# A change to a kernel

A Trainium2 kernel in Tile. Each change is traced through the code before it is run; then its result is given, and at the end why.

## The inputs

From the reference program:

~~~python
D_MODEL = 1024
BATCH = 1
SEQ = 512
DEPTH = 2
DEC_BATCH = 8
DEC_SEQ = 8
PAST_LEN = 4096
PAGE_SIZE = 128
N_MIXERS = 2
N_SSM_LAYERS = (DEPTH + 1) // 2
N_CONV_LAYERS = DEPTH // 2
GROUP_SIZE = 16
N_GROUPS = D_MODEL // GROUP_SIZE
P_STATE = 64
D_CONV = D_MODEL
CONV_W = 3
D_FF = 4 * D_MODEL
EPS = 1e-6
DT_MIN = 1e-3
DT_MAX = 1e-1
kernel_name = "s5_shortconv_macaron_decode_step"
~~~

The reference program's inputs, by name, type and shape:

~~~text
x_prompt: float32 [1, 512, 1024]
x_sample: float32 [8, 8, 1024]
state_ssm_re: float32 [1, 8, 64, 64]
state_ssm_im: float32 [1, 8, 64, 64]
cache_conv: float32 [1, 8, 2, 1024]
norm_g: float32 [2, 3, 1024]
final_norm_g: float32 [1024]
ffn_w_gate_up: float32 [2, 2, 1024, 8192]
ffn_w_down: float32 [2, 2, 4096, 1024]
ssm_lam_re: float32 [1, 64, 64]
ssm_lam_im: float32 [1, 64, 64]
ssm_log_dt: float32 [1, 64]
ssm_b_re: float32 [1, 64, 64, 16]
ssm_b_im: float32 [1, 64, 64, 16]
ssm_c_re: float32 [1, 64, 16, 64]
ssm_c_im: float32 [1, 64, 16, 64]
ssm_d: float32 [1, 1024]
ssm_w_glu: float32 [1, 1024, 2048]
conv_w_in: float32 [1, 1024, 3072]
conv_w: float32 [1, 3, 1024]
conv_w_out: float32 [1, 1024, 1024]
~~~

## The kernel

This version passes the check below. Parts that the changes do not touch are left out, as marked.

~~~python
from contextlib import ExitStack
import concourse.bass as bass
import concourse.tile as tile
from concourse import mybir
from concourse.masks import make_identity
from concourse._compat import with_exitstack
F32 = mybir.dt.float32
F32R = mybir.dt.float32r
I32 = mybir.dt.int32
AF = mybir.ActivationFunctionType
ALU = mybir.AluOpType
MUL, ADD, SUB = ALU.mult, ALU.add, ALU.subtract
P = 128
D = 1024
NT = 8
FF = 4096
TC = 8
NS = 8
NK = 64
W = NS + NK
N = TC * W
NH = N // 2
G = 64
NP = 64
PAIRS = 32
EPS = 1e-6
MAGIC = 12582912.0
@with_exitstack
def trunk_kernel(ctx: ExitStack, tc: tile.TileContext, a, o):
# ... lines 30 to 36 stand in the diff
    stp = ctx.enter_context(tc.tile_pool(name="stp", bufs=1))
    psp = ctx.enter_context(tc.tile_pool(name="psp", bufs=4, space=bass.MemoryType.PSUM))
    dram = ctx.enter_context(tc.tile_pool(name="dram", bufs=1, space=bass.MemoryType.DRAM))
    ctx.enter_context(tc.manual_schedule())
    uid = [0]
    def nm(s):
        uid[0] += 1
        return f"{s}_{uid[0]}"
    def ctile(shape, dt, name):
        return const.tile(shape, dt, name=name, tag=name)
    def act(shape=(P, 2, N), dt=F32R, name="act"):
        return actp.tile(list(shape), dt, name=nm(name), tag="act")
    def tmpt(shape=(P, N), name="tmp"):
        return tmp.tile(list(shape), F32, name=nm(name), tag="tmp")
    def psum():
        return psp.tile([P, 2, 512], F32, name=nm("ps"), tag="ps")
    def h2(t):
        return t.rearrange("p (b n) -> p b n", b=2)
    def raw32(t):
        return t.bitcast(F32)
# ... lines 57 to 77 stand in the diff
    GF, GD, GW = 6, 7, 8
# ... lines 79 to 116 stand in the diff
        return u
    state = {}
    def square_in(i):
        if i == 0:
            state["acc"] = stp.tile([P, N], F32, name=nm("acc"), tag="acc")
            S.activation(state["acc"], x[:, i], AF.Square)
        else:
            t = tmpt(name="sq")
            S.activation(t, x[:, i], AF.Square)
            V.tensor_add(state["acc"], state["acc"], t)
    def scaled_in(i, g):
        t = act(name="xg")
        S.activation(t[:, 0], x[:, i], AF.Copy, scale=g)
# ... lines 130 to 143 stand in the diff
        S.activation(r, v, AF.Ln)
        S.activation(r, r, AF.Exp, scale=-0.5)
        n = tmpt(name="newt")
        V.tensor_mul(n, r, r)
        V.tensor_mul(n, n, v)
        V.tensor_scalar(n, n, -0.5, 1.5, op0=MUL, op1=ADD)
        rs = stp.tile([P, N], F32, name=nm("rstd"), tag="rstd")
        V.tensor_mul(rs, r, n)
        state["rstd"] = rs
    def ffn(l, f, after):
        wgu, wd = a["ffn_w_gate_up"][l, f], a["ffn_w_down"][l, f]
        hs, gates = {}, {}
# ... lines 156 to 158 left out
                V.tensor_mul(h2(t), ps[:, :, :NH], h2(state["rstd"]))
# ... lines 160 to 165 left out
                V.tensor_mul(h2(t), ps[:, :, :NH], h2(state["rstd"]))
# ... lines 167 to 177 left out
            return go
        def gu_pair(d):
            ug = unit(wgu[:, d * P:(d + 2) * P], 8, 2 * P)
            uu = unit(wgu[:, FF + d * P:FF + (d + 2) * P], 8, 2 * P)
            xs = lambda: state["xg"]
            out = []
# ... lines 184 to 191 stand in the diff
            for hf in range(2):
                u = unit(wd[c * 512:(c + 1) * 512, hf * 512:(hf + 1) * 512], 4, 512)
                for s in range(2):
# ... lines 195 to 201 stand in the diff
                steps.extend(down_steps(c - 1))
            steps.extend(gu_pair(4 * c + 2))
# ... lines 204 to 230 stand in the diff
    wt_d = dram.tile([NT, P, 1024], F32, name="wt_d")
    z_d = dram.tile([NT, P, 15, 16], F32, name="z_d")
    pw_d = dram.tile([2, TC, PAIRS, P], F32, name="pw_d")
    bb_d = dram.tile([2, 16, PAIRS, P], F32, name="bb_d")
    u_d = dram.tile([NT, P, N], F32, name="u_d")
    y_d = dram.tile([NT, 8, P, W], F32, name="y_d")
# ... lines 237 to 240 left out
    ts_ = V.tensor_scalar
    stt = V.scalar_tensor_tensor
    def exp_exact(out, z, t1, t2):
        ts_(t1, z, 88.0, -87.0, op0=ALU.min, op1=ALU.max)
        ts_(t2, t1, 1.4426950408889634, MAGIC, op0=MUL, op1=ADD)
# ... lines 246 to 248 left out
        ts_(exi, t2, 127.0, 8388608.0, op0=ADD, op1=MUL)
# ... lines 250 to 252 left out
        stt(out, out, 1.0, exi.bitcast(F32), op0=ADD, op1=MUL)
    def bg_load():
        rows = act([96, P], F32, "lamrows")
        GP.dma_start(rows[0:32], a["ssm_lam_re"][0].rearrange("(t g) p -> t (g p)", g=2))
        GP.dma_start(rows[32:64], a["ssm_lam_im"][0].rearrange("(t g) p -> t (g p)", g=2))
        dl = act([96, 2], F32, "ldt")
        GP.dma_start(dl[64:96], a["ssm_log_dt"][0].rearrange("(t g) -> t g", g=2))
# ... lines 260 to 273 stand in the diff
        state["lr"], state["li"] = par[:, 0], par[:, 1]
        V.tensor_copy(par, ps[:, 0, 0:96].rearrange("p (a t) -> p a t", a=3))
        state["dt"] = sm()
        state["t"] = [sm() for _ in range(6)]
        t = state["t"]
        exp_exact(state["dt"], par[:, 2], t[0], t[1])
    def bg_mag():
# ... lines 281 to 285 left out
    def bg_trig():
        th = state["th"]
        m, r, z, s, c, e = state["t"]
        ts_(m, th, 0.6366197723675814, MAGIC, op0=MUL, op1=ADD)
# ... lines 290 to 297 left out
        stt(s, s, 1.0, r, op0=ADD, op1=MUL)
# ... lines 299 to 302 left out
        ts_(c, c, 1.0, None, op0=ADD)
    def bg_quadrant():
        m, r, z, s, c, e = state["t"]
        ts_(z, m, 0.25, -0.375, op0=MUL, op1=ADD)
        ts_(z, z, MAGIC, None, op0=ADD)
# ... lines 308 to 310 left out
        ts_(q1, m, 1.0, None, op0=ALU.is_equal)
        ts_(ge2, m, 2.0, None, op0=ALU.is_ge)
        ts_(z, m, 2.0, None, op0=ALU.is_equal)
        ts_(od, m, 3.0, None, op0=ALU.is_equal)
# ... lines 315 to 336 left out
    def bg_powers():
# ... lines 338 to 349 left out
    def bg_fcoef():
# ... lines 351 to 372 left out
    def bg_unit_powers():
        er, ei, mg = state["c1"], state["s1"], state["mag"]
        t1, t2 = state["t"][0], state["t"][1]
        for _ in range(3):
# ... lines 377 to 405 left out
    def bg_bbar():
# ... lines 407 to 414 left out
    def bg_bb_out():
        bb = state["bb"]
        for q in range(2):
            ps = psum()
            for u in range(4):
                T.transpose(ps[:, 0, u * P:(u + 1) * P],
                            bb[:, q, u * 8:(u + 1) * 8].rearrange("p t c -> p (t c)"), ident)
            t = tmpt([P, 4, P], "bbT")
# ... lines 423 to 433 stand in the diff
                            rev[:, u * 4:(u + 1) * 4].rearrange("p j t -> p (j t)"), ident)
            t = tmpt([P, 2, P], "pwT")
            S.activation(t.rearrange("p u x -> p (u x)"), ps[:, 0, 0:256], AF.Copy)
            GP.dma_start(pw_d[q].rearrange("(u j) t x -> (j t) u x", u=2), t)
    def bg_ws_load(i):
        def go():
            pr = act([P, 2, 512], F32, "pri")
# ... lines 441 to 450 stand in the diff
    def bg_ws(i):
        def go():
            pr, br = state.pop(("ws", i))
            ws = act([P, 2, 512], F32, "ws")
            t1, t2 = tmpt(name="wst")[:, :512], tmpt(name="wst")[:, :512]
            cmul(ws[:, 0], ws[:, 1], pr[:, 0], pr[:, 1], br[:, 0], br[:, 1], t1, t2)
            GP.dma_start(ws_d[i], ws.rearrange("p a b -> p (a b)"))
        return go
    def bg_c_load():
        c_in = act([P, 2, 4, P], F32, "c_in")
        for q, s in enumerate(("ssm_c_re", "ssm_c_im")):
            v = a[s][0].rearrange("(u t g) c p -> u g t c p", u=4, g=2)
            for u in range(4):
                for g in range(2):
                    GP.dma_start(c_in[:, q, u, g * NP:(g + 1) * NP], v[u, g])
        state["c_in"] = c_in
# ... lines 467 to 473 stand in the diff
        state["cc"] = cc
        for q in range(2):
            ps = psum()
            for u in range(4):
                T.transpose(ps[:, 0, u * P:(u + 1) * P], state["c_in"][:, q, u], ident)
            S.activation(cc[:, q].rearrange("p t c -> p (t c)"), ps[:, 0, :], AF.Copy)
    def bg_q(i):
        def go():
            cc = state["cc"]
            sl = slice(4 * i, 4 * i + 4)
            q = act([P, 2, 4, 16, 9], F32, "q")
            state["q", i] = q
            sh = [P, 4, 16, 9]
            cr, ci = (cc[:, k, sl, :, None].to_broadcast(sh) for k in range(2))
            pr, pi = (t[:, sl, None, :].to_broadcast(sh) for t in (pwr, pwi))
            t1, t2 = (tmpt(name="qt").rearrange("p (t c n) -> p t c n", t=4, c=16) for _ in range(2))
            V.tensor_mul(t1, cr, pr)
            V.tensor_mul(t2, ci, pi)
            V.tensor_sub(q[:, 0], t1, t2)
            V.tensor_mul(t1, cr, pi)
            V.tensor_mul(t2, ci, pr)
            stt(q[:, 1], t1, -1.0, t2, op0=MUL, op1=SUB)
            bd, bb = bdiag[i % 2], state["bb"]
            for g in range(2):
                s = slice(g * NP, (g + 1) * NP)
                S.activation(bd[s, :, :, g], bb[s, :, sl], AF.Copy)
        return go
    def bg_lag(i):
        def go():
            q, bd = state["q", i], bdiag[i % 2]
            wy = act([P, 2, 4, 16, TC], F32, "wy")
            for k in range(2):
# ... lines 506 to 513 stand in the diff
                             start=k == 0, stop=k == 1)
            kk = tmpt([P, TC, 16], "lagk")
            stt(kk[:, 0], dmask, gcol(GD, i), ps[:, 0, 0:16], op0=MUL, op1=ADD)
            S.activation(kk[:, 1:], ps[:, 0, 16:P].rearrange("p (n c) -> p n c", c=16), AF.Copy)
            GP.dma_start(z_d[i, :, 7:15], kk)
        return go
    def bg_toep(i):
        def go():
            t = act([P, 8, TC, 16], F32, "toep")
            state["toep", i] = t
            zv = z_d[i].rearrange("(g c) l d -> c g l d", c=16)
            tv = t.rearrange("(c j) g n d -> j c g n d", j=TC)
            for j in range(TC):
                GP.dma_start(tv[j], zv[:, :, 7 - j:15 - j, :])
        return go
    def bg_toep_out(i):
        def go():
            t = state.pop(("toep", i))
            w = act([P, 8, 16, TC], F32, "toepp")
            S.activation(w, t.rearrange("p g n d -> p g d n"), AF.Copy)
            GP.dma_start(wt_d[i], w.rearrange("p g d n -> p (g d n)"))
        return go
    def bg_s0_load():
# ... lines 537 to 541 left out
    def bg_s0():
        ps = psum()
        for q in range(4):
            T.transpose(ps[:, 0, q * P:(q + 1) * P], state["s0in"][:, q], ident)
        for q in range(2):
            V.tensor_copy(s0[:, q], ps[:, 0, q * 256:(q + 1) * 256].rearrange("p (s t) -> p t s", t=PAIRS))
        b = [P, PAIRS, NS]
        ar, ai = (t[:, :, 8:9].to_broadcast(b) for t in (pwr, pwi))
# ... lines 550 to 602 stand in the diff
        c2 = cosT[:, None, sl].to_broadcast([P, 2, 4, NK])
        def t512(name):
            return tmpt(name=name)[:, :512].rearrange("p (q t k) -> p q t k", q=2, t=4)
        Sv = pv[:, :, :, NS:W]
        v, t2 = t512("v"), t512("t2")
# ... lines 608 to 617 stand in the diff
                                 v[:, q].rearrange("p t k -> p (t k)"), 0.0, op0=MUL, op1=ADD)
        V.tensor_mul(v, g, c2)
        V.tensor_mul(t2[:, 0], g[:, 1], s)
# ... lines 621 to 643 stand in the diff
    def ssm_split(i):
# ... lines 645 to 671 stand in the diff
            for u in range(2):
                T.transpose(ps[:, 0, (2 * q + u) * P:(2 * q + u + 1) * P],
                            ns[:, q, 4 * u:4 * u + 4].rearrange("p s t -> p (s t)"), ident)
        t = tmpt([P, 4, P], "nsout")
        S.activation(t.rearrange("p a b -> p (a b)"), ps[:, 0, :], AF.Copy)
        for q, n in enumerate(("new_re_s", "new_im_s")):
            GP.dma_start(o[n][0].rearrange("(u s) (t g) p -> (s t) u (g p)", u=2, g=2), t[:, 2 * q:2 * q + 2])
        ps = psum()
# ... lines 680 to 685 left out
    def glu():
# ... lines 687 to 700 left out
        xs = lambda: state["xg"]
        first = len(steps)
        for i in range(0, NT, 2):
            ua = unit(w[:, i * P:(i + 2) * P], 8, 2 * P)
            ub = unit(w[:, D + i * P:D + (i + 2) * P], 8, 2 * P)
# ... lines 706 to 723 stand in the diff
            S.activation(cache, ps[:, 0, 0:P].rearrange("p (i e) -> p i e", e=16), AF.Copy)
        def scaled(key):
            def go(ps):
                t = tmpt(name="cv")
                V.tensor_mul(h2(t), ps[:, :, :NH], h2(state["rstd"]))
                g[key] = t
            return go
# ... lines 731 to 737 stand in the diff
                S.activation(head[:, :, 0:NS], cache[:, i].rearrange("p (s w) -> p w s", w=2), AF.Copy)
                tail = zp[:, 8 * W:].rearrange("p (w k) -> p w k", w=2)
                S.activation(head[:, :, NS + 1:], tail[:, :, NS:W - 1], AF.Copy)
                zl = zlast[:, i].rearrange("p (w e) -> p w e", w=2)
                S.activation(zl[:, :, 0:NS], tail[:, :, 0:NS], AF.Copy)
                S.activation(zl[:, :, NS:], tail[:, :, W - 1:], AF.Copy)
# ... lines 744 to 765 left out
        def rows_out():
# ... lines 767 to 776 left out
        xs = lambda: state["xg"]
        first = len(steps)
        for i in range(0, NT, 2):
            uc = unit(w_in[:, D + i * P:D + (i + 2) * P], 8, 2 * P)
            uv = unit(w_in[:, 2 * D + i * P:2 * D + (i + 2) * P], 8, 2 * P)
            for s in range(2):
                steps.append(Step(uc, s, xs, [scaled(("c", i + s))]))
                steps.append(Step(uv, s, xs, [value(i + s)]))
# ... lines 785 to 880 stand in the diff
_OUTS = [("y_prompt", (1, 512, 1024)), ("y_sample", (8, 8, 1024)),
         ("new_re_p", (1, 1, 64, 64)), ("new_im_p", (1, 1, 64, 64)), ("new_conv_p", (1, 1, 2, 1024)),
         ("new_re_s", (1, 8, 64, 64)), ("new_im_s", (1, 8, 64, 64)), ("new_conv_s", (1, 8, 2, 1024))]
def kernel(**inputs):
    import numpy as _np
# ... lines 886 to 901 left out
~~~

## The check

Each version is built for the chip and then run in the instruction-level simulator with its race detector on. The run must end, and the outputs must be finite and agree with the reference within bounds. A version can fail by a data race, a semaphore race, a deadlock, NaN or inf, wrong values, a read of memory that it has not written, or a refusal by the build. The simulator fills memory that was never written with NaN and refuses most reads of bytes that still belong to an earlier tile. Tile gives a tile its slot at its first write; tiles of one tag take their slots in the order in which the code first writes them, while other ready work may be reordered; a deadlock over slots is found when the kernel is built.

## Change 1, to the kernel above

~~~diff
--- before.py
+++ after.py
@@ -30,7 +30,7 @@
     nc = tc.nc
     V, S, T, GP, SP = nc.vector, nc.scalar, nc.tensor, nc.gpsimd, nc.sync
     const = ctx.enter_context(tc.tile_pool(name="const", bufs=1))
-    actp = ctx.enter_context(tc.tile_pool(name="actp", bufs=18))
+    actp = ctx.enter_context(tc.tile_pool(name="actp", bufs=20))
     rawp = ctx.enter_context(tc.tile_pool(name="rawp", bufs=3))
     wp = ctx.enter_context(tc.tile_pool(name="wp", bufs=3))
     tmp = ctx.enter_context(tc.tile_pool(name="tmp", bufs=6))
@@ -57,21 +57,14 @@
     x = ctile([P, NT, N], F32, "x")
     ident = ctile([P, P], F32, "ident")
     make_identity(nc, ident)
-    ones = ctile([P, P], F32R, "ones")
-    GP.memset(raw32(ones), 1.0)
-    xin = []
-    for j in range(TC):
-        t = act([W, D], F32, "xin")
-        q = (SP, S)[j % 2]
-        q.dma_start(t[:NS], a["x_sample"][:, j, :])
-        q.dma_start(t[NS:], a["x_prompt"][0].rearrange("(k j) d -> j k d", j=TC)[j])
-        xin.append(t)
+    ones = ctile([P, P], F32, "ones")
+    GP.memset(ones, 1.0)
     NV = 88
     prow = act([NV, P], F32, "prow")
-    GP.dma_start(prow[0:48], a["norm_g"].rearrange("l n (i p) -> (l n i) p", p=P))
-    GP.dma_start(prow[48:56], a["final_norm_g"].rearrange("(i p) -> i p", p=P))
-    GP.dma_start(prow[56:64], a["ssm_d"].rearrange("l (i p) -> (l i) p", p=P))
-    GP.dma_start(prow[64:88], a["conv_w"].rearrange("l w (i p) -> (l w i) p", p=P))
+    S.dma_start(prow[0:48], a["norm_g"].rearrange("l n (i p) -> (l n i) p", p=P))
+    S.dma_start(prow[48:56], a["final_norm_g"].rearrange("(i p) -> i p", p=P))
+    S.dma_start(prow[56:64], a["ssm_d"].rearrange("l (i p) -> (l i) p", p=P))
+    S.dma_start(prow[64:88], a["conv_w"].rearrange("l w (i p) -> (l w i) p", p=P))
     vecs = ctile([P, NV], F32, "vecs")
     def gcol(n, i):
         return vecs[:, n * 8 + i:n * 8 + i + 1]
@@ -79,38 +72,54 @@
     class Unit:
         def __init__(self, src, nk, w):
             self.src, self.nk, self.w, self.left = src, nk, w, w * nk // D
-        def load(self):
-            self.t = rawp.tile([P, 2048], F32, name=nm("raw"), tag="raw")
-            self.v = self.t[:, :self.nk * self.w].rearrange("p (k m) -> p k m", k=self.nk)
-            SP.dma_start(self.v, self.src.rearrange("(k p) m -> p k m", p=P))
+        def load(self, part=None):
+            if part in (None, 0):
+                self.t = rawp.tile([P, 2048], F32, name=nm("raw"), tag="raw")
+                self.v = self.t[:, :self.nk * self.w].rearrange("p (k m) -> p k m", k=self.nk)
+            h = D // self.nk
+            c = slice(0, self.w) if part is None else slice(part * h, part * h + h)
+            SP.dma_start(self.v[:, :, c], self.src.rearrange("(k p) m -> p k m", p=P)[:, :, c])
     class Step:
-        def __init__(self, unit, sub, rhs, evac, pre=None, post=None):
-            self.unit, self.sub, self.rhs, self.evac = unit, sub, rhs, evac
-            self.pre, self.post = pre, post
+        def __init__(self, unit, sub, rhs, evac, post=None):
+            self.unit, self.sub, self.rhs, self.evac, self.post = unit, sub, rhs, evac, post
             self.nk = unit.nk
             self.nm = 8 // unit.nk
-        def split(self):
+            self.ps = None
+            self.k_major = False
+        def split(self, pool=None):
             w = D // self.nk
             src = self.unit.v[:, :, self.sub * w:(self.sub + 1) * w]
-            self.wh = wp.tile([P, self.nk, w], F32R, name=nm("wh"), tag="wh")
-            self.wl = wp.tile([P, self.nk, w], F32R, name=nm("wl"), tag="wl")
+            if pool:
+                self.wh, self.wl = (pool((P, self.nk, w), F32R, n) for n in ("wh", "wl"))
+            else:
+                self.wh = wp.tile([P, self.nk, w], F32R, name=nm("wh"), tag="wh")
+                self.wl = wp.tile([P, self.nk, w], F32R, name=nm("wl"), tag="wl")
             S.activation(self.wh, src, AF.Copy)
             V.tensor_sub(self.wl, src, raw32(self.wh))
-        def matmuls(self):
-            self.ps = []
+        def mm(self, m, k, x, halves=(0, 1)):
+            if self.ps is None:
+                self.ps = [None] * self.nm
+            if self.ps[m] is None:
+                self.ps[m] = psum()
+            c = slice(m * P, (m + 1) * P)
+            for wt, part in ((self.wh, 0), (self.wh, 1), (self.wl, 0)):
+                for b in halves:
+                    T.matmul(self.ps[m][:, b, :NH], wt[:, k, c], x[:, part, b * NH:(b + 1) * NH],
+                             start=k == 0 and wt is self.wh and part == 0,
+                             stop=k == self.nk - 1 and wt is self.wl)
+        def matmuls(self, ks=None):
             xs = self.rhs()
-            for m in range(self.nm):
-                ps = psum()
-                self.ps.append(ps)
-                c = slice(m * P, (m + 1) * P)
-                for k in range(self.nk):
-                    first, last = k == 0, k == self.nk - 1
-                    for wt, part in ((self.wh, 0), (self.wh, 1), (self.wl, 0)):
-                        for b in range(2):
-                            T.matmul(ps[:, b, :NH], wt[:, k, c], xs[k][:, part, b * NH:(b + 1) * NH],
-                                     start=first and wt is self.wh and part == 0,
-                                     stop=last and wt is self.wl)
+            ks = range(self.nk) if ks is None else ks
+            if self.k_major:
+                for k in ks:
+                    for m in range(self.nm):
+                        self.mm(m, k, xs[k])
+            else:
+                for m in range(self.nm):
+                    for k in ks:
+                        self.mm(m, k, xs[k])
     units, steps = [], []
+    starts, pairs, glu_first = [], [], []
     def unit(src, nk, w):
         u = Unit(src, nk, w)
         units.append(u)
@@ -130,14 +139,9 @@
         V.scalar_tensor_tensor(t[:, 1], x[:, i], g, raw32(t[:, 0]), op0=MUL, op1=SUB)
         return t
     def rstd_of_acc():
-        hl = act(name="acchl")
-        S.activation(hl[:, 0], state["acc"], AF.Copy)
-        V.tensor_sub(hl[:, 1], state["acc"], raw32(hl[:, 0]))
         ps = psum()
         for b in range(2):
-            for part in range(2):
-                T.matmul(ps[:, b, :NH], ones, hl[:, part, b * NH:(b + 1) * NH],
-                         start=part == 0, stop=part == 1)
+            T.matmul(ps[:, b, :NH], ones, state["acc"][:, b * NH:(b + 1) * NH], start=True, stop=True)
         v = tmpt(name="var")
         V.tensor_scalar(h2(v), ps[:, :, :NH], 1.0 / D, EPS, op0=MUL, op1=ADD)
         r = tmpt(name="r0")
@@ -184,8 +188,6 @@
             for s in range(2):
                 out.append(Step(ug, s, xs, [gate(d + s)]))
                 out.append(Step(uu, s, xs, [up(d + s)]))
-            if d == 0:
-                out[0].post = rstd_of_acc
             return out
         def down_steps(c):
             out = []
@@ -195,7 +197,9 @@
                     i = hf * 4 + s * 2
                     out.append(Step(u, s, lambda: [hs[c * 4 + k] for k in range(4)],
                                     [down(c, i), down(c, i + 1)]))
+            out[0].k_major = True
             return out
+        starts.append(len(steps))
         for c in range(8):
             steps.extend(gu_pair(4 * c))
             if c:
@@ -204,27 +208,36 @@
         steps.extend(down_steps(7))
     def next_norm(n):
         def go(i):
-            square_in(i)
             if i == 0:
                 state["xg_next"] = []
             state["xg_next"].append(scaled_in(i, gcol(n, i)))
+            square_in(i)
             if i == NT - 1:
                 state["xg"] = state["xg_next"]
         return go
     bg = []
-    cosT = ctile([P, PAIRS, NK], F32, "cosT")
-    sinT = ctile([P, PAIRS, NK], F32, "sinT")
+    trig = ctile([P, 2, PAIRS * NK], F32, "trig")
+    cosT, sinT = (trig[:, q].rearrange("p (t k) -> p t k", k=NK) for q in range(2))
     mag8 = ctile([P, PAIRS], F32, "mag8")
     s0 = ctile([P, 2, PAIRS, NS], F32, "s0")
     ns = ctile([P, 2, NS, PAIRS], F32, "ns")
     hfin = ctile([P, 2, PAIRS], F32, "hfin")
-    small = ctile([P, 40, PAIRS], F32, "small")
-    pwr = ctile([P, PAIRS, 9], F32, "pwr")
-    pwi = ctile([P, PAIRS, 9], F32, "pwi")
-    bdiag = [ctile([P, 2, 4, 2, 16], F32, f"bdiag{i}") for i in range(2)]
+    scr = ctile([P, 2368], F32, "scr")
+    def cut(at, *dims):
+        n = 1
+        for d in dims:
+            n *= d
+        names = [f"a{k}" for k in range(len(dims))]
+        return scr[:, at:at + n].rearrange(f"p ({' '.join(names)}) -> p {' '.join(names)}",
+                                           **dict(zip(names, dims)))
+    small = cut(0, 40, PAIRS)
+    bdiag = [cut(1280 + 256 * k, 2, 4, 2, 16) for k in range(2)]
+    pwr, pwi = cut(1792, PAIRS, 9), cut(2080, PAIRS, 9)
+    Hb = [cut(584 * k, 2, 292) for k in range(2)]
+    magT = [cut(1168 + 256 * k, 4, NK) for k in range(2)]
     dmask = ctile([P, 16], F32, "dmask")
-    magT = [ctile([P, 4, NK], F32, f"magT{i}") for i in range(2)]
-    Hb = [ctile([P, 2, 320], F32, f"H{i}") for i in range(2)]
+    warm = ctile([P, 1], F32, "warm")
+    strip = ctile([P, P + TC], F32, "strip")
     exi = ctile([P, PAIRS], I32, "exi")
     ws_d = dram.tile([NT, P, 1024], F32, name="ws_d")
     wy_d = dram.tile([NT, P, 1024], F32, name="wy_d")
@@ -260,14 +273,13 @@
         state["rows"], state["dl"] = rows, dl
         for b in bdiag:
             GP.memset(b, 0.0)
-        for b in magT:
-            GP.memset(b, 0.0)
-        for b in Hb:
-            GP.memset(b, 0.0)
+        GP.memset(strip, 0.0)
+        GP.memset(strip.rearrange("p (a b) -> p a b", b=TC)[:, :, TC - 1:], 1.0)
+    def bg_rows():
+        S.activation(state["rows"][64:96].rearrange("t (g p) -> t g p", g=2),
+                     state["dl"][64:96, :, None].to_broadcast([32, 2, NP]), AF.Copy)
     def bg_params():
-        rows, dl = state["rows"], state["dl"]
-        S.activation(rows[64:96].rearrange("t (g p) -> t g p", g=2),
-                     dl[64:96, :, None].to_broadcast([32, 2, NP]), AF.Copy)
+        rows = state["rows"]
         ps = psum()
         T.transpose(ps[:, 0, 0:96], rows, ident[:96, :96])
         par = sm(3)
@@ -423,11 +435,14 @@
             S.activation(t.rearrange("p u x -> p (u x)"), ps[:, 0, :], AF.Copy)
             for u in range(4):
                 GP.dma_start(bb_d[q].rearrange("c t x -> t c x")[u * 8:(u + 1) * 8], t[:, u])
-    def bg_pw_out():
+    def bg_pw_rev():
         for q, pw in enumerate((pwr, pwi)):
-            rev = tmpt([P, TC, PAIRS], "rev")
+            rev = state["rev", q] = tmpt([P, TC, PAIRS], "rev")
             for j in range(TC):
                 S.activation(rev[:, j], pw[:, :, 7 - j], AF.Copy)
+    def bg_pw_out():
+        for q in range(2):
+            rev = state.pop(("rev", q))
             ps = psum()
             for u in range(2):
                 T.transpose(ps[:, 0, u * P:(u + 1) * P],
@@ -441,10 +456,10 @@
             br = act([P, 2, 512], F32, "bri")
             for q in range(2):
                 s = pw_d[q, 0, 4 * i:4 * i + 4, :]
-                GP.dma_start(pr[:, q], bass.AP(tensor=s.tensor, offset=s.offset,
+                SP.dma_start(pr[:, q], bass.AP(tensor=s.tensor, offset=s.offset,
                                                ap=[[0, 16], [PAIRS * P, TC], [1, 512]]))
                 s = bb_d[q, 0, 4 * i:4 * i + 4, :]
-                GP.dma_start(br[:, q], bass.AP(tensor=s.tensor, offset=s.offset,
+                SP.dma_start(br[:, q], bass.AP(tensor=s.tensor, offset=s.offset,
                                                ap=[[PAIRS * P, 16], [0, TC], [1, 512]]))
             state["ws", i] = (pr, br)
         return go
@@ -467,7 +482,7 @@
         zt = act([P, 112], F32, "zeros")
         GP.memset(zt, 0.0)
         for i in range(NT):
-            GP.dma_start(z_d[i].rearrange("p l c -> p (l c)")[:, 0:112], zt)
+            SP.dma_start(z_d[i].rearrange("p l c -> p (l c)")[:, 0:112], zt)
         V.tensor_reduce(dmask, ident.rearrange("p (b c) -> p c b", c=16), axis=mybir.AxisListType.X, op=ADD)
     def bg_c():
         cc = act([P, 2, PAIRS, 16], F32, "cT")
@@ -506,8 +521,8 @@
                 S.activation(wy[:, k], q[:, k, :, :, 1:9], AF.Copy)
             GP.dma_start(wy_d[i], wy.rearrange("p a t c j -> p (a t c j)"))
             ps = psum()
-            for t4 in range(4):
-                for k in range(2):
+            for k in range(2):
+                for t4 in range(4):
                     T.matmul(ps[32 * t4:32 * t4 + 32, 0, 0:P],
                              bd[:, k, t4].rearrange("p g c -> p (g c)"),
                              q[:, k, t4, :, 0:TC].rearrange("p c n -> p n c"),
@@ -550,53 +565,75 @@
         t1, t2 = (tmpt(name="s0t")[:, :256].rearrange("p (t s) -> p t s", s=NS) for _ in range(2))
         cmul(ns[:, 0].rearrange("p s t -> p t s"), ns[:, 1].rearrange("p s t -> p t s"),
              ar, ai, s0[:, 0], s0[:, 1], t1, t2)
-    bg += [bg_load, None, bg_params, bg_mag, bg_trig, bg_quadrant, bg_powers, bg_fcoef, bg_unit_powers,
-           bg_pw_out, bg_bbar, bg_bb_out]
+    def bg_clear():
+        for b in Hb + magT:
+            GP.memset(b, 0.0)
+    bg += [bg_load, None, None, bg_rows, bg_params, bg_mag, bg_trig, bg_quadrant, bg_powers, bg_fcoef, bg_pw_rev,
+           bg_unit_powers, bg_pw_out, bg_bbar, bg_s0_load, bg_bb_out]
     bg += [bg_table(lv, 0) for lv in range(1, 4)]
     for lv in (4, 5):
         bg += [bg_table(lv, 0), bg_table(lv, 1)]
-    bg += [bg_s0_load, None, bg_s0]
+    bg += [bg_s0]
     for i in range(NT):
-        bg += [bg_ws_load(i), None, bg_ws(i)]
-    bg += [bg_c_load, None, bg_c]
+        bg += [bg_ws_load(i), bg_ws(i)]
+    bg += [bg_c_load, None, None, None, bg_c, bg_q(0)]
     for i in range(NT):
-        bg += [bg_q(i), bg_lag(i)]
-        if i > 0:
-            bg += [bg_toep(i - 1)]
-        if i > 1:
-            bg += [bg_toep_out(i - 2)]
-    bg += [bg_toep(7), bg_toep_out(6), None, bg_toep_out(7)]
+        bg += [bg_lag(i), bg_toep(i), bg_q(i + 1) if i < NT - 1 else None, bg_toep_out(i)]
+    bg += [bg_clear]
     ss = {}
-    def ssm_consts(i, names):
-        for n, src in (("ws", ws_d), ("wy", wy_d), ("wt", wt_d)):
-            if n in names:
-                t = act([P, 1024], F32, n)
-                SP.dma_start(t, src[i])
-                ss[n, i] = t
-    def ssm_in(i):
-        u = tmpt(name="u")
-        stt(u, x[:, i], gcol(1, i), state["rstd"], op0=MUL, op1=MUL)
-        SP.dma_start(u_d[i], u)
-        U = act([P, 600], F32, "U")
-        GP.memset(U[:, N:], 0.0)
+    def ssm_load(n, i):
+        if i < NT:
+            t = act([P, 1024], F32, n)
+            SP.dma_start(t, {"ws": ws_d, "wy": wy_d, "wt": wt_d}[n][i])
+            ss[n, i] = t
+    def ssm_bounce(i):
+        t = tmpt(name="xg1")
+        S.activation(t, x[:, i], AF.Copy, scale=gcol(1, i))
+        S.dma_start(u_d[i], t)
+        U = act([P, N], F32, "U")
         src = u_d[i]
-        SP.dma_start(U[:, :N].rearrange("p (g k) -> p g k", k=W),
+        SP.dma_start(U.rearrange("p (g k) -> p g k", k=W),
                      bass.AP(tensor=src.tensor, offset=src.offset, ap=[[W, P], [16 * N, 8], [1, W]]))
         ss["U", i] = U
+        square_in(i)
+    def chunk_rstd():
+        ps = psum()
+        for j in range(TC):
+            T.matmul(ps[:, 0, 0:W], strip[:, TC - 1 - j:TC - 1 - j + P], state["acc"][:, j * W:(j + 1) * W],
+                     start=j == 0, stop=j == TC - 1)
+        v, r, n, R = (tmpt(name=k)[:, 0:W] for k in ("cv", "cr", "cn", "R"))
+        ts_(v, ps[:, 0, 0:W], 1.0 / D, EPS, op0=MUL, op1=ADD)
+        inv_sqrt(R, v, r, n)
+        return R
+    def inv_sqrt(out, v, r, n):
+        S.activation(r, v, AF.Sqrt)
+        V.reciprocal(r, r)
+        V.tensor_mul(n, r, r)
+        V.tensor_mul(n, n, v)
+        ts_(n, n, -0.5, 1.5, op0=MUL, op1=ADD)
+        V.tensor_mul(out, r, n)
+    def sqrt_table():
+        S.activation(warm, ones[:, 0:1], AF.Sqrt)
+    def ssm_scale(eng, i, R):
+        if i < NT:
+            U = ss["U", i].rearrange("p (g k) -> p g k", k=W)
+            eng.tensor_mul(U, U, R[:, None, :].to_broadcast([P, 8, W]))
     def ssm_state(i):
         U, ws = ss["U", i], ss.pop(("ws", i)).rearrange("p (q m) -> p q m", q=2)
         ps = psum()
+        for t4 in range(4):
+            for q in range(2):
+                for g2 in range(2):
+                    g = 2 * t4 + g2
+                    T.matmul(ps[g2 * NP:(g2 + 1) * NP, q, t4 * P:t4 * P + W],
+                             ws[:, q, t4 * P + g2 * NP:t4 * P + (g2 + 1) * NP],
+                             U[:, g * W:(g + 1) * W], start=True, stop=True)
+        return ps
+    def ssm_scan(i, ps):
         pv = ps.rearrange("p q (t k) -> p q t k", t=4)
-        for t4 in range(4):
-            for g2 in range(2):
-                g = 2 * t4 + g2
-                for q in range(2):
-                    T.matmul(ps[g2 * NP:(g2 + 1) * NP, q, t4 * P:t4 * P + 96],
-                             ws[:, q, t4 * P + g2 * NP:t4 * P + (g2 + 1) * NP],
-                             U[:, g * W:g * W + 96], start=True, stop=True)
         sl = slice(4 * i, 4 * i + 4)
         H, mg = Hb[i % 2], magT[i % 2]
-        Hv = H[:, :, 0:292].rearrange("p q (t k) -> p q t k", k=73)
+        Hv = H.rearrange("p q (t k) -> p q t k", k=73)
         S.activation(mg[:, :, 1:], mag8[:, sl, None].to_broadcast([P, 4, NK - 1]), AF.Copy)
         S.activation(Hv[:, :, :, 0:NS], s0[:, :, sl], AF.Copy)
         c, s = cosT[:, sl], sinT[:, sl]
@@ -608,10 +645,10 @@
         V.tensor_mul(v, Sv, c2)
         V.tensor_mul(t2[:, 0], Sv[:, 1], s)
         V.tensor_mul(t2[:, 1], Sv[:, 0], s)
+        nv = ns[:, :, :, sl].rearrange("p q s t -> p q t s")
+        V.tensor_add(nv, nv, pv[:, :, :, 0:NS])
         V.tensor_add(v[:, 0], v[:, 0], t2[:, 0])
         V.tensor_sub(v[:, 1], v[:, 1], t2[:, 1])
-        nv = ns[:, :, :, sl].rearrange("p q s t -> p q t s")
-        V.tensor_add(nv, nv, pv[:, :, :, 0:NS])
         g = t512("g")
         for q in range(2):
             V.tensor_tensor_scan(g[:, q].rearrange("p t k -> p (t k)"), mg.rearrange("p t k -> p (t k)"),
@@ -621,23 +658,28 @@
         V.tensor_mul(t2[:, 1], g[:, 0], s)
         V.tensor_sub(Hv[:, 0, :, 9:73], v[:, 0], t2[:, 0])
         V.tensor_add(Hv[:, 1, :, 9:73], v[:, 1], t2[:, 1])
-        S.activation(hfin[:, :, sl], Hv[:, :, :, 72], AF.Copy)
+    def ssm_final(i):
+        Hv = Hb[i % 2].rearrange("p q (t k) -> p q t k", k=73)
+        S.activation(hfin[:, :, 4 * i:4 * i + 4], Hv[:, :, :, 72], AF.Copy)
     def ssm_out(i):
         U, wt = ss.pop(("U", i)), ss.pop(("wt", i))
         wy = ss.pop(("wy", i)).rearrange("p (q t m) -> p q t m", q=2, t=4)
         H = Hb[i % 2]
         ps = psum()
-        for g in range(8):
-            t4, g2 = g // 2, g % 2
-            s = slice(g2 * NP, (g2 + 1) * NP)
-            out = ps[:, g2, t4 * P:t4 * P + 96]
-            T.matmul(out, wt[:, g * P:(g + 1) * P], U[:, g * W:g * W + 96], start=True, stop=False)
+        for t4 in range(4):
+            out = [ps[:, g2, t4 * P:t4 * P + W] for g2 in range(2)]
+            for g2 in range(2):
+                g = 2 * t4 + g2
+                T.matmul(out[g2], wt[:, g * P:(g + 1) * P], U[:, g * W:(g + 1) * W], start=True, stop=False)
             for q in range(2):
-                T.matmul(out, wy[s, q, t4], H[s, q, t4 * 73:t4 * 73 + 96], start=False, stop=q == 1)
+                for g2 in range(2):
+                    s = slice(g2 * NP, (g2 + 1) * NP)
+                    T.matmul(out[g2], wy[s, q, t4], H[s, q, t4 * 73:t4 * 73 + W], start=False, stop=q == 1)
         yg = tmpt(name="yg")
         S.activation(yg.rearrange("p (t g k) -> p g t k", g=2, k=W),
                      ps.rearrange("p g (t k) -> p g t k", k=P)[:, :, :, 0:W], AF.Gelu_apprx_tanh)
-        SP.dma_start(y_d[i].rearrange("g p k -> p g k"), yg.rearrange("p (g k) -> p g k", k=W))
+        S.dma_start(y_d[i].rearrange("g p k -> p g k"), yg.rearrange("p (g k) -> p g k", k=W))
+    def ssm_back(i):
         yt = tmpt(name="yt")
         SP.dma_start(yt, y_d[i].rearrange("g (c j) k -> (g c) (j k)", j=TC))
         ss["yt", i] = yt
@@ -645,27 +687,48 @@
         yt = ss.pop(("yt", i))
         y = act(name="y")
         S.activation(y[:, 0], yt, AF.Copy)
-        V.tensor_sub(y[:, 1], yt, raw32(y[:, 0]))
+        GP.tensor_sub(y[:, 1], yt, raw32(y[:, 0]))
         ss["y", i] = y
     def ssm_prefetch():
-        for i in range(2):
-            ssm_consts(i, ("ws", "wy", "wt"))
-    def ssm():
-        rstd_of_acc()
-        for i in range(3):
-            ssm_in(i)
-        for i in range(NT + 2):
+        sqrt_table()
+        for n, i in (("ws", 0), ("ws", 1), ("wy", 0), ("wt", 0), ("wy", 1), ("wt", 1)):
+            ssm_load(n, i)
+    def ssm(n):
+        g = steps[n:n + 4]
+        R = chunk_rstd()
+        ssm_scale(V, 0, R)
+        ssm_scale(V, 1, R)
+        def products(ms, ks):
+            for k in ks:
+                for m in ms:
+                    g[m].mm(0, k, ss["y", k])
+        for i in range(NT + 1):
             if i < NT:
-                ssm_state(i)
-            if i + 3 < NT:
-                ssm_in(i + 3)
-            if 1 <= i <= NT:
+                ps = ssm_state(i)
+                ssm_load("ws", i + 2)
+            if i >= 2:
+                ssm_back(i - 2)
+            if i < NT:
+                ssm_scan(i, ps)
+                ssm_scale(GP, i + 2, R)
+            if i >= 1:
+                ssm_final(i - 1)
                 ssm_out(i - 1)
-            if i + 2 < NT:
-                ssm_consts(i + 2, ("ws", "wy", "wt"))
-            if i >= 2:
-                ssm_split(i - 2)
+                ssm_load("wy", i + 1)
+                ssm_load("wt", i + 1)
+            if i >= 3:
+                ssm_split(i - 3)
+                products((0, 1), (i - 3,))
+        ssm_back(7)
+        split_next(act)
+        products((2, 3), range(6))
+        ssm_split(6)
+        ssm_split(7)
+        products((0, 1), (6, 7))
+        products((2, 3), (6, 7))
         state["xg"] = [ss["y", i] for i in range(NT)]
+        for k in range(4):
+            finish(n + k, 5 if k < 3 else 4)
     def after_ssm_state_out():
         ps = psum()
         for q in range(2):
@@ -706,18 +769,20 @@
             for s in range(2):
                 steps.append(Step(ua, s, xs, [val(i + s)]))
                 steps.append(Step(ub, s, xs, [gate(i + s)]))
-        steps[first].pre = ssm
+        glu_first.append(first)
         steps[first + 2].post = after_ssm_state_out
     def conv():
         w_in, w_out = a["conv_w_in"][0], a["conv_w_out"][0]
         g, ps_t = {}, {}
-        cache = const.tile([P, NT, 16], F32, name="cacheT", tag="cacheT")
-        zlast = const.tile([P, NT, 18], F32, name="zlast", tag="zlast")
-        zps = [const.tile([P, 2 * W + N], F32, name=f"zp{i}", tag=f"zp{i}") for i in range(1)]
+        zp = trig[:, 0, 0:2 * W + N]
+        cache = trig[:, 1, 0:128].rearrange("p (i e) -> p i e", e=16)
+        zlast = trig[:, 1, 128:272].rearrange("p (i e) -> p i e", e=18)
         def load_cache():
-            GP.memset(zps[0], 0.0)
-            t = act([16, D], F32, "cache_in")
-            GP.dma_start(t, a["cache_conv"][0].rearrange("s w d -> (s w) d"))
+            GP.memset(zp, 0.0)
+            state["cache"] = act([16, D], F32, "cache_in")
+            GP.dma_start(state["cache"], a["cache_conv"][0].rearrange("s w d -> (s w) d"))
+        def turn_cache():
+            t = state.pop("cache")
             ps = psum()
             for i in range(NT):
                 T.transpose(ps[:, 0, i * 16:(i + 1) * 16], t[:, i * P:(i + 1) * P], ident[:16, :16])
@@ -731,7 +796,6 @@
         def value(i):
             def go(ps):
                 scaled(("v", i))(ps)
-                zp = zps[0]
                 z = zp[:, 2 * W:]
                 V.tensor_mul(z, g.pop(("c", i)), g.pop(("v", i)))
                 head = zp[:, 0:2 * W].rearrange("p (w k) -> p w k", w=2)
@@ -785,96 +849,200 @@
             ub = unit(w_in[:, i * P:(i + 2) * P], 8, 2 * P)
             for s in range(2):
                 steps.append(Step(ub, s, xs, [gateb(i + s)]))
-        def post0():
-            rstd_of_acc()
-            load_cache()
-        steps[first].post = post0
+        starts.append(first)
+        steps[first - 12].post = load_cache
+        steps[first - 8].post = turn_cache
         hs = lambda: [g["h", k] for k in range(NT)]
         mid = len(steps)
         for i in range(0, NT, 2):
             uo = unit(w_out[:, i * P:(i + 2) * P], 8, 2 * P)
             for s in range(2):
                 steps.append(Step(uo, s, hs, [out(i + s)]))
-        steps[mid].post = rows_out
-    def final():
-        rstd_of_acc()
-        ys = []
-        for i in range(NT):
-            t = tmpt(name="yf") if i < 0 else act([P, N], F32, "yf")
-            stt(t, x[:, i], gcol(GF, i), state["rstd"], op0=MUL, op1=MUL)
-            ys.append(t)
-        yp = o["y_prompt"][0].rearrange("(k j) d -> j k d", j=TC)
-        for j in range(TC):
+        pairs.append(mid)
+        steps[mid + 1].post = rows_out
+    def tail(n):
+        last = steps[n:n + 4]
+        split_next(act)
+        hs = last[0].rhs()
+        yp = o["y_prompt"][0].rearrange("(k j) d -> k j d", j=TC)
+        J = TC // 2
+        sqrt_table()
+        for b in range(2):
+            cols = slice(b * NH, (b + 1) * NH)
+            if b == 0:
+                y = trig[0:W].rearrange("p a (j d) -> p (a j) d", d=D)
+                y = [y[:, j] for j in range(J)]
+            else:
+                y = []
+                for k in range(2):
+                    t = rawp.tile([P, 2048], F32, name=nm("y"), tag="raw")
+                    y += [t[0:W, :D], t[0:W, D:]]
+            acc = act([P, NH], F32, "acc2")
+            yx = {}
+            def rows(i):
+                ps = psum()
+                t = yx.pop(i)
+                for j in range(J):
+                    T.transpose(ps[:W, 0, j * P:(j + 1) * P], t[:, j * W:(j + 1) * W], ident)
+                for k in range(2):
+                    src = ps[:W, 0, k * 256:(k + 1) * 256].rearrange("p (j d) -> p j d", j=2)
+                    first = y[2 * k]
+                    dst = bass.AP(tensor=first.tensor, offset=first.offset + i * P,
+                                  ap=[list(first.ap[0]), [D, 2], [1, P]])
+                    if k:
+                        S.activation(dst, src, AF.Copy)
+                    else:
+                        V.tensor_copy(dst, src)
+            for i in range(NT):
+                st, m = last[i // 2], i % 2
+                ps = psum()
+                for k in range(4):
+                    for wt, part in ((st.wh, 0), (st.wh, 1), (st.wl, 0)):
+                        T.matmul(ps[:, 0, :NH], wt[:, k, m * P:(m + 1) * P], hs[k][:, part, cols],
+                                 start=k == 0 and wt is st.wh and part == 0, stop=k == 3 and wt is st.wl)
+                stt(x[:, i, cols], ps[:, 0, :NH], 0.5, x[:, i, cols], op0=MUL, op1=ADD)
+                yx[i] = act([P, NH], F32, "yx")
+                S.activation(yx[i], x[:, i, cols], AF.Copy, scale=gcol(GF, i))
+                if i == 0:
+                    S.activation(acc, x[:, i, cols], AF.Square)
+                else:
+                    t = tmpt([P, NH], "sq")
+                    S.activation(t, x[:, i, cols], AF.Square)
+                    V.tensor_add(acc, acc, t)
+                if i:
+                    rows(i - 1)
+            rows(NT - 1)
             ps = psum()
-            for i in range(NT):
-                T.transpose(ps[:W, i // 4, (i % 4) * P:(i % 4 + 1) * P], ys[i][:, j * W:(j + 1) * W], ident)
-            t = act([W, D], F32, "yrow")
-            if j % 2:
-                S.activation(t, ps[:W].rearrange("p b n -> p (b n)"), AF.Copy)
-            else:
-                V.tensor_copy(t, ps[:W].rearrange("p b n -> p (b n)"))
-            SP.dma_start(o["y_sample"][:, j, :], t[:NS])
-            SP.dma_start(yp[j], t[NS:])
-    ffn(0, 0, square_in)
+            for j in range(J):
+                T.matmul(ps[:W, 0, j:j + 1], acc[:, j * W:(j + 1) * W], ones[:, 0:1], start=True, stop=True)
+            v, r, t, rs = (tmpt([W, J], k) for k in ("tv", "tr", "tn", "ts"))
+            ts_(v, ps[:W, 0, 0:J], 1.0 / D, EPS, op0=MUL, op1=ADD)
+            inv_sqrt(rs, v, r, t)
+            for j in range(J):
+                if j % 2:
+                    S.activation(y[j], y[j], AF.Copy, scale=rs[:, j:j + 1])
+                else:
+                    ts_(y[j], y[j], rs[:, j:j + 1], None, op0=MUL)
+                SP.dma_start(yp[:, b * J + j], y[j][NS:W])
+                S.dma_start(o["y_sample"][:, b * J + j], y[j][0:NS])
+    ffn(0, 0, ssm_bounce)
     last_ffn1 = len(steps)
     glu()
     ffn(0, 1, next_norm(3))
     ffn(1, 0, next_norm(4))
     conv()
-    ffn(1, 1, square_in)
-    steps[last_ffn1 - 1].post = ssm_prefetch
-    LA = 2
+    ffn(1, 1, lambda i: None)
+    steps[last_ffn1 - 5].post = ssm_prefetch
     loaded, done = [0], [0]
     def load_next():
         if loaded[0] < len(units):
             units[loaded[0]].load()
             loaded[0] += 1
-    def split_next():
+    def split_next(pool=None):
         if done[0] < len(steps):
             st = steps[done[0]]
-            st.split()
+            st.split(pool)
             st.unit.left -= 1
             if st.unit.left == 0:
                 load_next()
             done[0] += 1
-    for _ in range(3):
-        load_next()
-    ps = psum()
-    T.transpose(ps[:, 0, 0:NV], prow, ident[:NV, :NV])
-    V.tensor_copy(vecs, ps[:, 0, 0:NV])
-    for j in range(TC):
-        ps = psum()
-        for i in range(NT):
-            T.transpose(ps[:, i // 4, (i % 4) * P:(i % 4) * P + W], xin[j][:, i * P:(i + 1) * P], ident[:W, :W])
-        pv = ps.rearrange("p b (i k) -> p b i k", k=P)[:, :, :, 0:W]
-        xv = x.rearrange("p (b i) n -> p b i n", b=2)[:, :, :, j * W:(j + 1) * W]
-        if j % 2:
-            S.activation(xv, pv, AF.Copy)
-        else:
-            V.tensor_copy(xv, pv)
-    split_next()
-    for i in range(NT):
-        next_norm(0)(i)
-    split_next()
-    for n, st in enumerate(steps):
-        split_next()
-        if st.pre:
-            st.pre()
-        st.matmuls()
+    def finish(n, ahead=4):
+        st = steps[n]
+        for ps, e in zip(st.ps, st.evac):
+            e(ps)
         if n >= 4 and bg:
             f = bg.pop(0)
             if f:
                 f()
-        if n == last_ffn1 - 1:
-            assert not bg, len(bg)
-        if st.post and st.post in (rstd_of_acc,) or (st.post and getattr(st.post, "__name__", "") == "post0"):
-            st.post()
-            st.post = None
-        for ps, e in zip(st.ps, st.evac):
-            e(ps)
+        while done[0] < min(n + ahead, len(steps) - 1):
+            split_next()
         if st.post:
             st.post()
-    final()
+    def pair(n, between=None):
+        st = steps[n:n + 2]
+        xs = st[0].rhs()
+        for k in range(NT):
+            if between:
+                between(k)
+            for t in st:
+                t.mm(0, k, xs[k])
+    def start(n, between=None):
+        pair(n, between)
+        if between:
+            split_next()
+        steps[n + 2].matmuls(range(4))
+        rstd_of_acc()
+        finish(n)
+        finish(n + 1)
+        steps[n + 2].matmuls(range(4, 8))
+        finish(n + 2)
+    xin = []
+    def load_x(i):
+        t = act([W, TC, P], F32, "xin")
+        SP.dma_start(t[NS:], a["x_prompt"][0].rearrange("(k j) d -> k j d", j=TC)[:, :, i * P:(i + 1) * P])
+        GP.dma_start(t[:NS], a["x_sample"][:, :, i * P:(i + 1) * P])
+        xin.append(t)
+    load_x(0)
+    units[0].load(0)
+    load_x(1)
+    units[1].load(0)
+    for i in range(2, NT):
+        load_x(i)
+    units[0].load(1)
+    units[1].load(1)
+    loaded[0] = 2
+    load_next()
+    ps = psum()
+    T.transpose(ps[:, 0, 0:NV], prow, ident[:NV, :NV])
+    V.tensor_copy(vecs, ps[:, 0, 0:NV])
+    state["xg"] = [act(name="xg") for _ in range(NT)]
+    state["acc"] = stp.tile([P, N], F32, name=nm("acc"), tag="acc")
+    turned = {}
+    def turn(i):
+        ps = turned[i] = psum()
+        for j in range(TC):
+            T.transpose(ps[:, j // 4, (j % 4) * W:(j % 4 + 1) * W], xin[i][:, j], ident[:W, :W])
+    def take(k):
+        if k == 0:
+            turn(0)
+        if k + 1 < NT:
+            turn(k + 1)
+        ps = turned.pop(k)[:, :, :NH]
+        t = state["xg"][k]
+        g = gcol(0, k)
+        S.activation(h2(t[:, 0]), ps, AF.Copy, scale=g)
+        stt(h2(t[:, 1]), ps, g, h2(raw32(t[:, 0])), op0=MUL, op1=SUB)
+        V.tensor_copy(h2(x[:, k]), ps)
+        if k == 0:
+            S.activation(h2(state["acc"]), ps, AF.Square)
+        else:
+            sq = tmpt(name="sq")
+            S.activation(h2(sq), ps, AF.Square)
+            GP.tensor_add(state["acc"], state["acc"], sq)
+    split_next()
+    split_next()
+    n = 0
+    while n < len(steps) - 4:
+        if n == 0:
+            start(0, take)
+            n += 3
+        elif n in starts:
+            start(n)
+            n += 3
+        elif n in glu_first:
+            ssm(n)
+            n += 4
+        elif n in pairs:
+            pair(n)
+            finish(n)
+            finish(n + 1)
+            n += 2
+        else:
+            steps[n].matmuls()
+            finish(n)
+            n += 1
+        assert not bg or n < last_ffn1 - 5, len(bg)
+    tail(n)
 _INS = ["x_prompt", "x_sample", "state_ssm_re", "state_ssm_im", "cache_conv", "norm_g", "final_norm_g",
         "ffn_w_gate_up", "ffn_w_down", "ssm_lam_re", "ssm_lam_im", "ssm_log_dt", "ssm_b_re", "ssm_b_im",
         "ssm_c_re", "ssm_c_im", "ssm_d", "ssm_w_glu", "conv_w_in", "conv_w", "conv_w_out"]
~~~

### Trace

1. Inventory of the hunks.
- `actp` goes from 18 to 20 slots. `ones` becomes F32. `xin` moves to the end. `prow` loads move to the S queue.
- `Unit.load(part)`, `Step.mm`, `matmuls(ks)`, `k_major` and `split(pool)` replace `pre` and the old loop.
- `rstd_of_acc` does one fp32 matmul per half.
- `small`, `bdiag`, `pwr`, `pwi`, `Hb`, `magT` become cuts of one tile `scr`. cos/sin become `trig`, later reused for `zp`, `cache`, `zlast` and the output rows. `strip` and `warm` are new.
- The bg list is reordered, some DMAs move to SP, and the `bg_lag` matmul order changes.
- The ssm phase: `ssm_bounce`, `chunk_rstd`, a late scale on GP, GLU products inside the loop.
- `final` becomes `tail`. The driver becomes `start`, `pair`, `finish`, `take`.

2. SBUF space. The largest `act` tile is 2*576*4 = 4608 B, so 20 slots are 92160. `rawp` 24576, `wp` 2 tags*3*4096 = 24576, `tmp` 6*2304 = 13824, `stp` 4608. Const: 18432+512+512+352+16384+128+2048+2048+256+9472+64+32+544+128 = 50912. The sum is 210656 against about 212,800. The same sum for the old version is 212000 (it had 16640 for the separate scratch tiles and 3968 for the conv tiles), so the total falls.

3. Do the cuts of `scr` clobber live data? `small` 0..1280, `bdiag` 1280..1792, `pwr` 1792..2080, `pwi` 2080..2368: disjoint. `Hb` 0..1168 and `magT` 1168..1680 overlap `small` and `bdiag`. Their first writer is `bg_clear`, placed after `bg_lag(7)`, the last reader of `bdiag`; `mag8`, `s0`, `ns` and `trig` lie elsewhere. H column 8 and magT column 0 stay zero, as the scan needs. The matmul slice ends at 3*73+72 = 291, within 292.

4. Does bg finish in time? Count: 16+3+4+1+16+6+32+1 = 79 entries, popped from n=4 to n=82. The first ffn has 96 steps, and the assert bites from n=91. The prefetch hangs on step 91, whose xg products are then issued, and `ws_d`, `wy_d`, `wt_d` are written.

5. Startup. `prow` 1 + xin 8 + xg 8 = 17 act slots of 20. `turn(k+1)` plus `turned[k]` plus the two product tiles is 4 PSUM slots, all there are. At k=1, `turn(2)` needs the slot of `turned[0]`, whose readers are S and V operations before it. No cycle. The transposes put j at bank j//4, column (j%4)*72, which is the 288-column half that `h2` names. S and V both read that bank, and Tile orders same-bank pairs.

6. `load(0)` fills columns 0..127 and `load(1)` 128..255 of units 0 and 1. Steps 0 and 1 use sub 0; step 2 is split after all loads. `start` then holds ps0, ps1, ps2 and the rstd tile: 4. Splits run to step 2 before `finish(0)`, so step 3 takes the wp slot of step 0 after its products.

7. Accumulation bits. In `bg_lag`, k is now outer, so four groups stay open in one bank. Does a later `start` clear an earlier group? Each output is `ps[32*t4:32*t4+32, ...]`, its own quadrant. The Trainium skill's PSUM page states that the zero region is bank x written quadrants, and groups in different quadrants are independent. In `ssm_out` the open pair is `ps[:, 0]` and `ps[:, 1]`, two banks, so the two row tiles of the `wy` products also write different banks. `k_major` uses separate PSUM tiles per m and separate banks per half.

8. `strip`: ones at columns 7, 15, ..., 135. The slice for j starts at 7-j, so output row m sees a one where m mod 8 = j. R[p,k] is therefore the rstd for position j = p mod 8. U[p,g,k] reads flat p*72 + g*9216 + k; with p = 8c+j that is row 16g+c, column 72j+k. They agree. The scale touches U 0 and 1 on V, later i+2 on GP before `ssm_state(i+2)`. U has exactly 576 columns and the last slice ends at 576, so the dropped padding is not read.

9. tmp slots in the ssm loop, trip i=3: R, yt(0), yt(1), v, t2, g = 6 of 6. After the scan v, t2, g are dead, then `yg`, then `ssm_split(0)` frees yt(0). A middle trip is equal; at i=8 there is no scan and R is dead. A yg still leaving by DMA waits only for earlier work. The fit is tight, but each request waits backward only.

10. act slots: after prefetch 4 hs + 6 + 8 U = 18. At i=0 U 8, six constants; ws(2) takes room that ws(0) gives. GLU: y 8 + next xg 8 + wh/wl 2 = 18. In the bg loop: xg 8, hs 6, and bb (if it is an act tile; that line is left out), cc, q, toep, toepp 5 = 19. PSUM: g[0], g[1] held, `ssm_state` and `ssm_out` add two: 4. After the loop all four GLU tiles.

11. Splits around ssm: done is n+3 at entry, and `split_next(act)` gives step n+3 its weights before `products((2, 3), ...)`. `finish(n, 5)` splits n+4 into the freed slot of step n.

12. `GP.tensor_sub(y[:, 1], ...)` and `GP.tensor_add` have SBUF operands only, legal for GpSimd. The F32R output from GpSimd is new; the Trainium skill does not say it is forbidden. `sqrt_table` reads `ones` and writes `warm`; no unwritten read.

13. Conv: `load_cache` at first-12 zeroes `zp` in `trig`, whose cos/sin readers ended in ssm. `turn_cache` at first-8 writes `cache` before any `value` step. `zlast` gets 8+1 columns twice, all 18. `mid+1` is finished inside the pair, so `rows_out` still runs.

14. Tail: the while loop ends at len-4, three steps are split and the fourth goes to act. Step i//2, m = i%2 matches `i = hf*4+s*2`. `dst` steps D over two adjacent rows of `y`: for trig 0/1024 and 2048/3072, for raw tiles 0/1024 each. V and S read halves of one bank, ordered by Tile. Sums land at [w, j], matching `rs[:, j:j+1]`; `yp[:, b*J+j]` takes rows 8..71. The old global final norm is fully covered.

15. Weighing. Nothing found fails. The riskiest access is the zeroing of `Hb`/`magT` over old scratch, closed by `bg += [bg_clear]` standing after every bg reader. Residual risks are the six-of-six tmp fit, left-out bg lines that may hold tmp across `bg_pw_rev`, and the GpSimd F32R output. The forecast is a pass.

Verdict before the run: it passes the check (chance of passing: 77 in 100).

### Result

The version passed the check.

## Why change 1 passed

A near version deadlocked:

~~~text
DeadlockException: Deadlock detected!
Tile raw_472_4650 (needed by I-4651, InstDMACopy from kernel.py::81) is waiting for a slot of tag 'raw' of pool 'rawp' (bufs=3); all of that tag's slots are held by raw_426_4177, raw_440_4314, raw_454_4451.
Tile toepp_457_4505 (needed by I-4506, InstActivation from kernel.py::548) is waiting for a slot of tag 'act' of pool 'actp' (bufs=18); all of that tag's slots are held by bbar_148_1520, cT_365_3610, h_350_3434, h_360_3551, h_401_3957, h_414_4092, h_429_4231, h_443_4368, q_449_4436, toep_444_4371, xg_14_147, xg_15_148, xg_16_149, xg_17_150, xg_18_151, xg_19_152, xg_20_153, xg_21_154.
[cut]
~~~

From that version to this one:

~~~diff
--- before.py
+++ after.py
@@ -31,5 +31,5 @@
     V, S, T, GP, SP = nc.vector, nc.scalar, nc.tensor, nc.gpsimd, nc.sync
     const = ctx.enter_context(tc.tile_pool(name="const", bufs=1))
-    actp = ctx.enter_context(tc.tile_pool(name="actp", bufs=18))
+    actp = ctx.enter_context(tc.tile_pool(name="actp", bufs=20))
     rawp = ctx.enter_context(tc.tile_pool(name="rawp", bufs=3))
     wp = ctx.enter_context(tc.tile_pool(name="wp", bufs=3))
~~~

The place most likely to break is the number of `act` slots in the background loop. The list runs `bg_lag(i), bg_toep(i), bg_q(i + 1)`, `bg_toep_out(i)`. So when `toepp` is first written, `q` for the next tile and `toep` for this one are both live, beside `bb` and `cc`. The feed-forward part holds eight `xg` and up to six `h`, since `down_steps(c - 1)` follows `gu_pair(4 * c)`. That makes 8 + 6 + 5 = 19, and `bufs=20` leaves one slot.

The near version differs only in `bufs=18`. Its message lists exactly the 18 holders: eight `xg`, six `h`, `bbar`, `cT`, `q_449` and `toep_444`. `toepp_457` is the nineteenth. `toep_444` is freed only after the activation that writes `toepp`. The `raw` wait is likely a consequence: a raw slot is freed by a split, whose `S.activation` stands later on the same engine. Message and code agree on the deciding rule, that a tile gets its slot at its first write.

The two extra slots cost 2 * 4608 = 9216 bytes per partition. They fit because the scratch tiles were merged into `scr` and the conv tiles moved into `trig`: 210656 of about 212,800.

The trace in hindsight. Step 10 decided it: "bb (if it is an act tile; that line is left out), cc, q, toep, toepp 5 = 19". The message confirms the count and names `bbar_148_1520` in tag `act`. Step 2 shows that 20 slots fit; its sums, 210656 and 212000, recount.



Step 15 ranks the zeroing of `Hb` and `magT` as riskiest and never sets 19 against 20, although the margin is one slot. Step 10 rested on a left-out line for `bb`; step 12 left the F32R output from GpSimd open. The pass settles for the checker the tmp fit of step 9, the left-out tmp users and that output. None of these was run on a chip.

To carry over. When background work is reordered beside a main loop that shares one pool tag, count the tiles live at each new first write in the worst main-loop phase, and compare that count with `bufs` as well as the bytes with the space.
